# A change to a kernel

A Trainium2 kernel in Tile. Each change is traced through the code before it is run; then its result is given, and at the end why.

## The inputs

From the reference program:

~~~python
D_MODEL = 1024
BATCH = 1
SEQ = 512
DEPTH = 1
DEC_BATCH = 1
DEC_SEQ = 1024
PAST_LEN = 128
HEAD_DIM = 64
GRID_W = 64
Q_BLOCK = 128
ROPE_THETA = 10000.0
EPS = 1e-6
A_HEADS = D_MODEL // (2 * HEAD_DIM)
A_KV_HEADS = max(1, A_HEADS // 4)
A_WIDTH = A_HEADS * HEAD_DIM
A_KV = A_KV_HEADS * HEAD_DIM
B_HEADS = D_MODEL // (4 * HEAD_DIM)
B_QK = B_HEADS * 2 * HEAD_DIM
B_WIDTH = B_HEADS * 2 * HEAD_DIM
MIX_WIDTH = A_WIDTH + B_WIDTH
IN_SIZES = (A_WIDTH, A_KV, A_KV, A_WIDTH, B_QK, B_QK, B_WIDTH, B_WIDTH)
IN_WIDTH = sum(IN_SIZES)
IN_SPLITS = tuple(int(v) for v in np.cumsum(IN_SIZES)[:-1])
kernel_name = "hybrid_gqa_axial_diffattn_encoder"
_drawn_inputs = setup_inputs
def setup_inputs(seed: int = 0) -> dict:
    key = jax.random.key(seed)
    ks = jax.random.split(key, 14)
    f = jnp.float32
    nrm = lambda k, shape, s: jax.random.normal(k, shape, f) * s
    return {
        "x_prompt": nrm(ks[0], (BATCH, SEQ, D_MODEL), 1.0),
        "x_sample": nrm(ks[1], (DEC_BATCH, DEC_SEQ, D_MODEL), 1.0),
        "g_norm": 1.0 + nrm(ks[2], (DEPTH, D_MODEL), 0.02),
        "w_in": nrm(ks[3], (DEPTH, D_MODEL, IN_WIDTH), D_MODEL ** -0.5),
        "a_q_norm": 1.0 + nrm(ks[4], (DEPTH, HEAD_DIM), 0.02),
        "a_k_norm": 1.0 + nrm(ks[5], (DEPTH, HEAD_DIM), 0.02),
        "b_lambda_q1": nrm(ks[6], (DEPTH, HEAD_DIM), 0.1),
        "b_lambda_k1": nrm(ks[7], (DEPTH, HEAD_DIM), 0.1),
        "b_lambda_q2": nrm(ks[8], (DEPTH, HEAD_DIM), 0.1),
        "b_lambda_k2": nrm(ks[9], (DEPTH, HEAD_DIM), 0.1),
        "b_subln": 1.0 + nrm(ks[10], (DEPTH, 2 * HEAD_DIM), 0.02),
        "w_out": nrm(ks[11], (DEPTH, MIX_WIDTH, D_MODEL), MIX_WIDTH ** -0.5),
        "g_final": 1.0 + nrm(ks[12], (D_MODEL,), 0.02),
    }
def setup_inputs(seed=0):
    import zlib
    import numpy as np
    out = dict(_drawn_inputs(seed))
    spreads = {}
    factors = {'g_norm': 4.176,
     'a_q_norm': 8.0,
     'a_k_norm': 8.0,
     'b_lambda_q1': 6.512,
     'b_lambda_k2': 8.0,
     'b_subln': 23.872,
     'g_final': 8.354}
    for name, (base, spread) in spreads.items():
        noise = np.random.default_rng([zlib.crc32(name.encode()), seed]).standard_normal(out[name].shape)
        drawn = base * np.exp(spread * noise) if base else spread * noise
        out[name] = __import__('jax').numpy.asarray(drawn.astype(out[name].dtype))
    for name, factor in factors.items():
        out[name] = (out[name] * factor).astype(out[name].dtype)
    return out
~~~

## The kernel

This version passes the check below. Parts that the changes do not touch are left out, as marked.

~~~python
import heapq
import math
from contextlib import ExitStack
import numpy as np
import concourse.bass as bass
import concourse.tile as tile
from concourse import mybir
from concourse.masks import make_identity
from concourse._compat import with_exitstack
F16 = mybir.dt.float16
F32 = mybir.dt.float32
AF = mybir.ActivationFunctionType
ALU = mybir.AluOpType
AX = mybir.AxisListType
P = 128
D = 1024
KT = D // P
HD = 64
# ... lines 19 to 21 left out
NTS = 8
NT = NTP + NTS
COLS = {"qa": (0, 512), "kva": (512, 256), "ga": (768, 512), "qb": (1280, 512),
        "kb": (1792, 512), "vb": (2304, 512), "gb": (2816, 512)}
# ... lines 26 to 34 stand in the diff
FREE = {"PE": 19.6, "ACT": 16.0, "DVE": 17.6, "POOL": 12.0, "SP": 15.0}
class Op:
    def __init__(self, eng, dur, fn, deps, uses, kb):
        self.eng, self.dur, self.fn, self.kb = eng, dur, fn, kb
        self.deps = list({id(d): d for d in deps if d is not None}.values())
# ... lines 40 to 45 stand in the diff
class Plan:
    def __init__(self, rots):
        self.rots = rots
# ... lines 49 to 56 stand in the diff
            b.users.append(o)
        return o
    def lateness(self, order):
        for o in self.ops:
            o.succ, o.kids = [], []
        for o in self.ops:
            for d in o.deps:
                d.succ.append(o)
                d.kids.append(o)
        for rot, bufs in order.items():
            n = self.rots[rot]
            for a, b in zip(bufs, bufs[n:]):
                for u in a.users:
                    u.succ.append(b.first)
        state = {}
        stack = []
        for root in self.ops:
            if root.n in state:
                continue
            stack.append((root, iter(root.succ)))
            state[root.n] = 1
            while stack:
                o, it = stack[-1]
                nxt = next((s for s in it if s.n not in state), None)
                if nxt is not None:
                    state[nxt.n] = 1
                    stack.append((nxt, iter(nxt.succ)))
                    continue
# ... lines 85 to 91 stand in the diff
        left = {o.n: len(o.deps) for o in self.ops}
        ready_at = {}
        pending = {e: [] for e in ("PE", "ACT", "DVE", "POOL", "SP", "X")}
        for o in self.ops:
            o.start = o.fin = None
            if not left[o.n]:
                ready_at[o.n] = 0.0
                pending[o.eng].append(o)
# ... lines 100 to 106 stand in the diff
        heapq.heapify(events)
        def room(o, now):
            t = 0.0
            need = {}
            for b in o.uses:
                if id(b) not in taken:
                    need[b.rot] = need.get(b.rot, 0) + 1
                    k = len(heads[b.rot]) - self.rots[b.rot] + need[b.rot] - 1
                    if k >= 0:
                        old = heads[b.rot][k]
                        for u in old.users:
                            if u.fin is None:
                                return None
                            t = max(t, u.fin)
            return t
        while done < len(self.ops):
            if not events:
                stuck = [(o.eng, o.late, [b.rot for b in o.uses]) for e in pending.values() for o in e]
                raise RuntimeError(f"stuck after {done} of {len(self.ops)}: {stuck[:12]}")
# ... lines 126 to 131 stand in the diff
                for e in pending:
                    if free[e] > now + 1e-9:
                        continue
# ... lines 135 to 141 stand in the diff
                            continue
                        best = o
                    if best is None:
                        continue
                    o = best
                    pending[e].remove(o)
                    for b in o.uses:
                        if id(b) not in taken:
                            taken.add(id(b))
                            heads[b.rot].append(b)
                            b.first = o
                    o.start = now
                    if e == "SP":
                        free[e] = now + o.dur
# ... lines 156 to 162 stand in the diff
                    done += 1
                    again = True
# ... lines 165 to 173 stand in the diff
        for _ in range(3):
            order = self.schedule(order)
        for o in sorted(self.ops, key=lambda o: (o.start, o.n)):
            o.fn()
@with_exitstack
def kernel_body(ctx, tc, x_prompt, x_sample, g_norm, w_in, a_q_norm, a_k_norm,
                               lq1, lk1, lq2, lk2, b_subln, w_out, g_final, ropes, y_prompt, y_sample):
    nc = tc.nc
    ve, se, pe, ge, sy = nc.vector, nc.scalar, nc.tensor, nc.gpsimd, nc.sync
    const = ctx.enter_context(tc.tile_pool(name="const", bufs=1))
    keep = ctx.enter_context(tc.tile_pool(name="keep", bufs=1))
    tiny = ctx.enter_context(tc.tile_pool(name="tiny", bufs=6))
    dram = ctx.enter_context(tc.tile_pool(name="dram", bufs=1, space=bass.MemoryType.DRAM))
    ps_s = ctx.enter_context(tc.tile_pool(name="ps_s", bufs=2, space=bass.MemoryType.PSUM))
    ps_o = ctx.enter_context(tc.tile_pool(name="ps_o", bufs=2, space=bass.MemoryType.PSUM))
    ps_f = ctx.enter_context(tc.tile_pool(name="ps_f", bufs=2, space=bass.MemoryType.PSUM))
    big = ctx.enter_context(tc.tile_pool(name="big", bufs=NT))
    wp = ctx.enter_context(tc.tile_pool(name="wp", bufs=2))
    qp = ctx.enter_context(tc.tile_pool(name="qp", bufs=2))
    pp = ctx.enter_context(tc.tile_pool(name="pp", bufs=4))
# ... lines 194 to 207 left out
        ge.tensor_tensor(out=out, in0=in_, in1=mhalf[:, :n], op=ALU.pow)
# ... lines 209 to 211 left out
    ve.tensor_tensor(out=gn2, in0=gn, in1=gn, op=ALU.mult)
    xh = [None] * NT
    xl = [None] * NT
    kav = ctx.enter_context(tc.tile_pool(name="kav", bufs=1))
# ... lines 216 to 219 left out
    q_dram = [[dram.tile([P, 8, P], F16, name=f"qd{t}_{i}") for i in range(2)] for t in range(NT)]
    g_dram = [[dram.tile([P, 512], F32, name=f"gd{t}_{i}") for i in range(2)] for t in range(NT)]
    k_dram = [dram.tile([P, 8, 512], F16, name=f"kd{g}") for g in range(3)]
    v_dram = [dram.tile([P, 4, 256], F16, name=f"vd{t}") for t in range(NT)]
# ... lines 224 to 227 left out
    def cell(name, n=1):
        cst[name] = const.tile([P, n], F32, name="c_" + name)
        return cst[name]
    w4 = ctx.enter_context(tc.tile_pool(name="w4", bufs=4))
    rp = ctx.enter_context(tc.tile_pool(name="rp", bufs=2))
    p1a = ExitStack()
    tba = p1a.enter_context(tc.tile_pool(name="tba", bufs=1))
    class Block:
        pass
    def w_begin(nm, src, n, rowscale):
        b = Block()
# ... lines 239 to 245 stand in the diff
        return w_begin(nm, w_in[0][:, c0:c0 + n], n, gn)
    def w_fetch(b, chunks=range(4)):
        for h in chunks:
            if b.nm == "kva":
                if h % 2 == 0:
                    b.s4 = pp.tile([P, 4, 256], F32, name=f"wst_{b.nm}{h}", tag="p32")
                s2 = b.s4[:, 2 * (h % 2):2 * (h % 2) + 2, :]
            else:
                s2 = w4.tile([P, 2, 512], F32, name=f"wst_{b.nm}{h}", tag="w4")
            sy.dma_start(s2[:, :, :b.n], b.src[:, 2 * h:2 * h + 2, :])
            b.st += [s2[:, 0, :], s2[:, 1, :]]
    def w_squares(b, ks=range(KT), on_dve=()):
        n = b.n
        for k in ks:
            if k in on_dve:
                junk = tba.tile([P, 1024], F16, name="junkv")
                ve.scalar_tensor_tensor(junk[:, :n], b.st[k][:, :n], gn2[:, k:k + 1], b.st[k][:, :n],
                                        op0=ALU.mult, op1=ALU.mult, accum_out=b.ssum[:, k:k + 1])
            else:
                junk = (tba if b.nm in ("kva", "qa") else rp).tile([P, 1024], F16, name="junk", bufs=1)
# ... lines 266 to 270 left out
    def w_scale_1(b):
        nm = b.nm
        pool, tag = (ps_s, "S") if nm in ("kva", "qa") else (ps_f, "F")
        tot = pool.tile([P, KT], F32, name=f"tot_{nm}", tag=tag)
        pe.matmul(tot, ones, b.ssum, start=True, stop=True)
        t1 = tiny.tile([P, 1], F32, name="wt1")
        ve.tensor_reduce(t1, tot, axis=AX.X, op=ALU.add)
# ... lines 278 to 280 left out
        nm = b.nm
# ... lines 282 to 286 left out
        b.done = True
    def w_consts(b):
        nm = b.nm
        s = cst["s_" + nm]
        ve.reciprocal(cell("r_" + nm), s)
        if nm in ("qa", "kva"):
            ve.tensor_scalar(cell("eps_" + nm), s, EPS, s, op0=ALU.mult, op1=ALU.mult)
        if nm in ("ga", "gb"):
# ... lines 295 to 338 left out
        ge.tensor_tensor(out=ss[:, 0:1], in0=ss[:, 0:1], in1=ss[:, 1:2], op=ALU.add)
# ... lines 340 to 350 left out
    def x_turn(t):
        xT = big.tile([P, 2 * KT, P], F16, name=f"xT{t}", tag="big")
        sy.dma_start_transpose(xT, xs[t])
        xh[t] = xT[:, 0:KT, :]
        xl[t] = xT[:, KT:2 * KT, :]
# ... lines 356 to 358 left out
        for nm, vec in (("q", a_q_norm), ("k", a_k_norm)):
            gains[nm] = tba.tile([P, HD], F32, name="gain_" + nm)
            sy.dma_start(gains[nm], vec[0].partition_broadcast(P))
    def fetch_ropes():
# ... lines 363 to 366 left out
    def prepare_ropes():
        for nm in ("q", "k"):
            g = gains[nm]
            mx = cell("gmax_" + nm)
            sq = tba.tile([P, HD], F32, name="gsq_" + nm)
# ... lines 372 to 389 left out
        ve.tensor_tensor(out=gg, in0=cst["gmax_q"], in1=cst["gmax_k"], op=ALU.mult)
# ... lines 391 to 397 left out
    with tc.manual_schedule(engines=MS):
# ... lines 399 to 403 left out
        w_fetch(bq, (0,))
# ... lines 405 to 407 left out
        w_squares(bk, range(4, KT), on_dve=(5, 7))
        x_low(0)
        x_turn(0)
        w_fetch(bq, (1, 2, 3))
# ... lines 412 to 418 left out
        x_turn(1)
        w_split(bk, (4, 5, 6, 7))
        ps_k0 = ps_o.tile([P, 512], F32, name="pj_kva0", tag="O")
        for k in range(KT):
# ... lines 423 to 429 stand in the diff
        op("X", 0.001, lambda: None, uses=[b])
        return b
    def pe_op(dur, fn, deps=(), uses=()):
        return op("PE", dur, fn, deps, uses)
    x_buf = [None] * NT
    x_in = [None] * NT
    for t in range(2):
        x_buf[t] = held("big")
# ... lines 438 to 441 left out
    def plan_x(t):
        xr_b, xs_b = buf("p32"), buf("p16")
        x_buf[t] = buf("big")
        f = op("SP", 0.93, lambda: x_fetch(t), uses=[xr_b], kb=512)
        def square():
            xs[t] = p16p.tile([P, 2 * D], F16, name="xs", tag="p16")
            xrs[t] = tiny.tile([P, 1], F32, name="xss")
            se.activation(xs[t][:, D:2 * D], xr[t], AF.Square, accum_out=xrs[t])
        def rstd():
            ss = xrs[t]
            ge.tensor_scalar(ss, ss, 1.0 / D, EPS, op0=ALU.mult, op1=ALU.add)
            xrs[t] = tiny.tile([P, 1], F32, name="xrs")
            rsqrt_(xrs[t], ss)
        a = op("ACT", 1.24, square, [f], [xr_b, xs_b])
# ... lines 456 to 466 stand in the diff
                sq = tba.tile([P, HD], F32, name="gsq_" + nm)
                ve.tensor_tensor(out=sq, in0=gains[nm], in1=gains[nm], op=ALU.mult)
                ve.tensor_reduce(mx, sq, axis=AX.X, op=ALU.max)
                ve.tensor_scalar(mx, mx, 1e-36, None, op0=ALU.max)
        ri = {}
        def roots():
            for nm in ("q", "k"):
                ri[nm] = tiny.tile([P, 1], F32, name="gri")
                rsqrt_(ri[nm], cst["gmax_" + nm])
        gw = {}
        def scaled():
            for nm in ("k", "q"):
# ... lines 479 to 481 left out
                gw[nm] = tba.tile([P, HD], F32, name="gsw_" + nm)
# ... lines 483 to 489 left out
        def table(nm, n):
            fct = (gains if n == "ca" else gw)[nm]
            o = tba.tile([P, NTS, HD], F32, name=f"rope_{n}{nm}") if nm == "q" else rope_t[n]
            (ge if nm == "q" else ve).tensor_tensor(out=o, in0=rope_t[n],
# ... lines 494 to 496 left out
        b = op("POOL", 1.65, roots, [a])
        c = op("DVE", 1.9, scaled, [b])
        q1 = op("POOL", 1.3, lambda: table("q", "ca"), [f, c])
        q2 = op("POOL", 1.8, lambda: table("q", "sa"), [f, c])
        k1 = op("DVE", 0.7, lambda: table("k", "ca"), [q1])
# ... lines 502 to 507 stand in the diff
            for x in st:
# ... lines 509 to 515 stand in the diff
            sq.append(op("DVE" if on_dve else "ACT", 0.82 if on_dve else 0.9,
                         lambda k=k, d=(k,) if on_dve else (): w_squares(b, (k,), on_dve=d), [f[k // 2]], [st[k // 2]]))
        tot_b = buf("S")
        box = {}
        def total():
            box["tot"] = ps_s.tile([P, KT], F32, name=f"tot_{nm}", tag="S")
            pe.matmul(box["tot"], ones, b.ssum, start=True, stop=True)
        def total_2():
            box["t1"] = tiny.tile([P, 1], F32, name="wt1")
            ve.tensor_reduce(box["t1"], box["tot"], axis=AX.X, op=ALU.add)
            ve.tensor_scalar(box["t1"], box["t1"], 2.0 ** -20, 1e-30, op0=ALU.mult, op1=ALU.max)
        def ready():
            if nm == "wo1":
                b.gs = tiny.tile([P, KT], F32, name="wgs")
                ve.tensor_scalar(b.gs, rowf, cst["s_wo1"], None, op0=ALU.mult)
            else:
# ... lines 532 to 543 stand in the diff
                h = op("ACT", 0.71, lambda k=k: w_high(b, k), [r], [st[k // 2], w_b])
                split.append(op("DVE", 0.75, lambda k=k: w_low(b, k), [h], [st[k // 2], w_b]))
            w_ops[nm] = (r, split, w_b, b)
            return sq
        parked = []
        for k0 in range(0, KT, 2):
            x4_b = buf("x4")
            half = {}
            def park_high(k, half=half):
                if k % 2 == 0:
                    half["o"] = rp.tile([P, 2, 2, 512], F16, name="wpark", tag="x4")
# ... lines 555 to 564 left out
            for k in (k0, k0 + 1):
                prev = op("ACT", 0.71, lambda k=k, f=park_high: f(k), [r, prev], [st[k // 2], x4_b])
                los.append(op("DVE", 0.75, lambda k=k, f=park_low: f(k), [prev], [st[k // 2], x4_b]))
            parked.append(op("SP", 0.9, park_out, los, [x4_b], kb=512))
        w_b = buf("wp")
        def fetch():
            b.wh = wp.tile([P, KT, 512], F16, name="wh_wo1", tag="wh")
            b.wl = wp.tile([P, KT, 512], F16, name="wl_wo1", tag="wl")
            for k in range(0, KT, 4):
# ... lines 574 to 579 stand in the diff
    def plan_project(t, nm, pool="F"):
        n = COLS[nm][1]
        b = buf(pool)
        r, split, w_b, blk = w_ops[nm]
# ... lines 584 to 590 left out
        ops = []
        for k in range(KT):
            ops.append(pe_op(0.648 * n / 512, lambda k=k: step(k), [x_in[t], split[k]] + ops[-1:],
                             [b, x_buf[t], w_b]))
        return ops, b
    def head_sums(pv, nh, box, nm):
        box["sq"] = rp.tile([P, 8, HD], F32, name="sq", bufs=1)
        se.activation(box["sq"][:, :nh, :], pv, AF.Square)
    def head_var(nh, box, nm, eps):
        box["st"] = tiny.tile([P, nh], F32, name=nm + "st")
        ve.tensor_reduce(box["st"], box["sq"][:, :nh, :], axis=AX.X, op=ALU.add)
        ve.tensor_scalar(box["st"], box["st"], 1.0 / HD, cst[eps], op0=ALU.mult, op1=ALU.add)
# ... lines 603 to 605 left out
    def rope_mult(ps, nh, c, s, nsub, box):
        t1 = rp.tile([P, 8, HD], F32, name="t1")
        t2 = rp.tile([P, 8, HD], F32, name="t2")
        w = HD // nsub // 2
        if nsub == 1:
            pv = ps.rearrange("p h (b c) -> p h b c", b=2)
            tv = t2[:, :nh, :].rearrange("p h (b c) -> p h b c", b=2)
            cb = c.unsqueeze(1).broadcast_to([P, 2 * nh, w])
            sb = s.unsqueeze(1).broadcast_to([P, nh, w])
            ve.tensor_tensor(out=t1[:, :nh, :].rearrange("p h (b c) -> p (h b) c", b=2),
# ... lines 616 to 618 left out
        else:
            ve.tensor_tensor(out=t1[:, :nh, :], in0=ps, in1=c.unsqueeze(1).broadcast_to([P, nh, HD]),
                             op=ALU.mult)
            pv = ps.rearrange("p h (a b c) -> p h a b c", a=nsub, b=2)
            tv = t2[:, :nh, :].rearrange("p h (a b c) -> p h a b c", a=nsub, b=2)
            sv = s.rearrange("p (a b c) -> p a b c", a=nsub, b=2)
            for i in range(2):
                ve.tensor_tensor(out=tv[:, :, :, i, :], in0=pv[:, :, :, 1 - i, :],
# ... lines 627 to 636 stand in the diff
        ge.tensor_tensor(out=o[:, :nh, HD:P], in0=box["t1"][:, :nh, :], in1=o[:, :nh, 0:HD], op=ALU.subtract)
    k_in, v_in, q_in = [None] * NT, [None] * NT, {}
# ... lines 639 to 645 stand in the diff
            box["k"] = proj_ps["kva", t][:, 0:P].rearrange("p (h d) -> p h d", d=HD)
            se.copy(v_a[t][:, :, 0:HD], box["v"])
# ... lines 648 to 654 stand in the diff
        def turn():
            sy.dma_start_transpose(k_a[g][:, :, gi * P:(gi + 1) * P],
                                   box["o2"][:, 0, :2, :].rearrange("p h d -> p (h d)"))
        a = op("ACT", 0.25, vals, [last], [b])
        v_in[t] = op("DVE", 0.29, vals_low, [a], [b, va_b])
        s = op("ACT", 0.27, lambda: head_sums(box["k"], 2, box, "k"), [a], [b, sq_b])
        m = op("DVE", 0.55, lambda: head_var(2, box, "k", "eps_kva"), [s, w_ops["kva"][0]], [sq_b])
        r = op("POOL", 0.78, lambda: head_root(2, box, "k"), [m])
# ... lines 663 to 676 stand in the diff
        if nm == "qa":
            sq_b = buf("sq")
            def scales():
                ve.tensor_scalar(qsc[t], box["rs"], cst["gg"], None, op0=ALU.mult)
                ve.tensor_scalar(nqsc[t], qsc[t], -1.0, None, op0=ALU.mult)
            s = op("ACT", 0.59, lambda: head_sums(pv(), 8, box, "q"), [last], [b, sq_b])
            m = op("DVE", 1.0, lambda: head_var(8, box, "q", "eps_qa"), [s, w_ops["qa"][0]], [sq_b])
            r = op("POOL", 1.9, lambda: head_root(8, box, "q"), [m])
            qsc_in[t] = op("DVE", 0.75, scales, [r, gg_in])
            tabs, c, s_ = q_tables, "caq", "saq"
        else:
            tabs, c, s_ = [ropes_b_in], "cb", "sb"
        ro = op("DVE", 1.45, lambda: rope_mult(pv(), 8, rope_t[c][:, tt, :], rope_t[s_][:, tt, :], nsub, box),
# ... lines 690 to 697 stand in the diff
        def store():
            if nm == "kb":
# ... lines 700 to 708 stand in the diff
        vv = lambda: proj_ps["vb", t].rearrange("p (h d) -> p h d", d=P)
        def high():
            box["o"] = rp.tile([P, 2, 4, 256], F16, name="vt", tag="x4")[:, 0]
            se.copy(box["o"][:, :, 0:P], vv())
        def low():
            ve.tensor_tensor(out=box["o"][:, :, P:2 * P], in0=vv(), in1=box["o"][:, :, 0:P], op=ALU.subtract)
        h = op("ACT", 0.58, high, [last], [b, x4_b])
        lo = op("DVE", 0.69, low, [h], [b, x4_b])
        q_in["vb", t] = op("SP", 0.45, lambda: sy.dma_start(v_dram[t], box["o"]), [lo], [x4_b], kb=256)
    def post_g(t, nm, last, b):
        box = {}
        t1_b = buf("t1")
        def tanh():
            box["o"] = rp.tile([P, 512], F32, name="th", tag="t1")
            se.activation(box["o"], proj_ps[nm, t], AF.Tanh, scale=cst["hr_" + nm])
        def mult():
            ve.scalar_tensor_tensor(box["o"], box["o"], 1.0, proj_ps[nm, t], op0=ALU.add, op1=ALU.mult)
        h = op("ACT", 0.68, tanh, [last], [b, t1_b])
        lo = op("DVE", 0.68, mult, [h], [b, t1_b])
        q_in[nm, t] = op("SP", 0.45, lambda: sy.dma_start(g_dram[t][0 if nm == "ga" else 1], box["o"]), [lo],
# ... lines 729 to 735 left out
    bq_squares = plan_w("qa", bq, fetched=True)
# ... lines 737 to 740 left out
    seq = []
    posts = []
    post_kva(0, None, o_k0)
    for t in range(1, NT):
        ops, b = plan_project(t, "kva", "O")
# ... lines 746 to 748 left out
        ops, b = plan_project(u, "qa", "S" if u % 2 and u < 9 else "F")
        post_rows(u, "qa", ops[-1], b)
        seq += seq_k + ops
    ops, b = plan_project(NT - 1, "qa", "F")
    post_rows(NT - 1, "qa", ops[-1], b)
    seq += ops
    late = {}
    def change():
        p1a.close()
        late["ep"] = ctx.enter_context(tc.tile_pool(name="ep", bufs=2))
# ... lines 759 to 763 left out
            ab = ep.tile([P, 2, HD], F32, name=f"lq{i}", tag="sg")
# ... lines 765 to 767 left out
    def lambda_1():
        for i in range(2):
            at, bt = lam_box[i]
# ... lines 771 to 781 left out
        ve.tensor_tensor(out=nlam, in0=lam_box[1], in1=lam_box[0], op=ALU.subtract)
# ... lines 783 to 785 left out
        ve.tensor_tensor(out=bb, in0=bb, in1=nlam, op=ALU.max)
# ... lines 787 to 790 left out
    def fetch_late():
        ep = late["ep"]
        late["sub"] = ep.tile([P, 1], F32, name="subln", bufs=1)
        sy.dma_start(late["sub"], b_subln.rearrange("a p -> p a"))
        ropes_r = ropes.rearrange("j (t p) d -> j p t d", p=P)
        for i, n in ((2, "cb"), (3, "sb")):
            rope_t[n] = ep.tile([P, NTS, HD // 2], F32, name="rope_" + n, bufs=1)
            sy.dma_start(rope_t[n], ropes_r[i][:, :, HD // 2:HD])
        late["gfin"] = ep.tile([P, D], F32, name="gfin", bufs=1)
        sy.dma_start(late["gfin"], g_final.partition_broadcast(P))
    rowf = const.tile([P, KT], F32, name="rowf")
    def row_factors():
        ve.memset(rowf[:, 0:4], 1.0)
        ve.tensor_scalar(rowf[:, 4:8], late["sub"].broadcast_to([P, 4]), 1.0 - LAM_INIT, None, op0=ALU.mult)
    lam_b = [buf("sg"), buf("sg")]
    la = op("SP", 1.6, fetch_lambda, [swap], lam_b, kb=64)
# ... lines 807 to 809 left out
    le = op("ACT", 1.5, lambda_4, [ld])
    lam_in = op("DVE", 0.15, lambda_5, [le])
    ropes_b_in = op("SP", 1.6, fetch_late, [swap], kb=700)
    rowf_in = op("DVE", 0.25, row_factors, [ropes_b_in])
# ... lines 814 to 822 stand in the diff
                post_rows(t, nm, ops[-1], b)
            elif nm == "vb":
                post_v(t, ops[-1], b)
            else:
# ... lines 827 to 833 stand in the diff
        ts = TileState()
        ts.t, ts.half = t, half
        ts.T = 512 if t < NTP else 1024
        ts.kt0 = 0 if t < NTP else NTP
        ts.q_b, ts.o_b = buf("qp"), buf("O")
        ts.o = None
        def fetch():
            qd = q_dram[t][half]
            ts.q1 = qp.tile([P, 8, P], F16, name="q1")
            ts.q2 = qp.tile([P, 8, P], F16, name="q2")
# ... lines 844 to 846 left out
            ts.rs = tiny.tile([P, 8], F32, name="rs")
        ts.q_in = op("SP", 1.1, fetch, [q_in["qa" if half == 0 else "qb", t]], [ts.q_b], kb=512)
# ... lines 849 to 851 left out
    def plan_turn(st, dep, p_b, low_on):
        h_b, pT_b = buf("p16"), buf("pT")
        T = st["T"]
        big_ = T == 1024
        def high():
            st["o"] = p16p.tile([P, 2048], F16, name="p16")
            se.copy(st["o"][:, 0:T], st["p"][:, :T])
        def low():
            (ve if low_on == "DVE" else ge).tensor_tensor(out=st["o"][:, T:2 * T], in0=st["p"][:, :T],
                                                          in1=st["o"][:, 0:T], op=ALU.subtract)
        def turn():
            st["pT"] = pTp.tile([P, 16, P], F16, name="pT")
            sy.dma_start_transpose(st["pT"][:, 0:2 * T // P, :], st["o"][:, 0:2 * T])
# ... lines 865 to 871 stand in the diff
        st = {"T": 1024}
        s_b, p_b = buf("S"), buf("p32")
        def scores():
            st["S"] = ps_s.tile([P, 2, 512], F32, name="S", tag="S")
            for q, first in ((ts.q1, True), (ts.q2, False)):
                for j in range(2):
                    h = hs[j % n]
                    g = 0 if t < NTP else 1 + j
                    pe.matmul(st["S"][:, j, :], q[:, h, :], k_a[g][:, h // 4, :], start=first, stop=not first)
        def peak():
            S = st["S"]
            st["mx"] = tiny.tile([P, n], F32, name=f"mx{n}")
            ve.tensor_reduce(st["mx"], S if n == 2 else S.rearrange("p a b -> p (a b)"), axis=AX.X, op=ALU.max)
            st["nb"] = tiny.tile([P, n], F32, name=f"nb{n}")
            for j, h in enumerate(hs):
                ve.tensor_scalar(st["nb"][:, j:j + 1], st["mx"][:, j:j + 1], nqsc[t][:, h:h + 1], lna,
                                 op0=ALU.mult, op1=ALU.add)
# ... lines 889 to 908 left out
        tiles = range(0, NTP) if t < NTP else range(NTP, NT)
# ... lines 910 to 912 left out
        tr, pT_b = plan_turn(st, e, p_b, "DVE")
# ... lines 914 to 916 left out
    def plan_gate_a(ts, exps_, last):
        sg_b = buf("sg")
        def fetch():
# ... lines 920 to 925 left out
        def gate():
# ... lines 927 to 930 left out
        c = op("DVE", 0.69, lambda: ve.tensor_tensor(out=ts.g, in0=ts.o, in1=ts.g, op=ALU.mult), [b, last],
               [sg_b, ts.o_b])
# ... lines 933 to 957 left out
    def plan_b(ts, h):
        t, T = ts.t, ts.T
        st = {"T": T}
        tiles = range(0, NTP) if t < NTP else range(NTP, NT)
# ... lines 962 to 1030 left out
        tr, pT_b = plan_turn(st, r, p_bs[0], "POOL")
# ... lines 1032 to 1045 left out
    def plan_gate_b(ts, es, last):
        m_b, sg_b, sq_b, x4_b, mT_b = (buf(f"kav{ts.t % 2}"), buf("sg"), buf("sq"), buf("x4"), buf("mT"))
        ts.mT_b = mT_b
        def fetch():
            ts.m = kav.tile([P, D], F32, name="mixed", tag=f"kav{ts.t % 2}")
            sy.dma_start(ts.m[:, 0:512], m_dram[ts.t])
            ts.sg = late["ep"].tile([P, 4, P], F32, name="sgb", tag="sg")
            sy.dma_start(ts.sg, g_dram[ts.t][1].rearrange("p (h d) -> p h d", d=P))
        def square():
            ts.sq = rp.tile([P, 4, P], F32, name="sqb", tag="sq", bufs=1)
# ... lines 1056 to 1083 left out
        def turn():
            ts.mT = late["ep"].tile([P, 2 * KT, P], F16, name="mT")
            sy.dma_start_transpose(ts.mT, ts.ms)
        def undo():
            ts.usr = tiny.tile([P, 1], F32, name="musr")
            ve.reciprocal(ts.usr, ts.sc)
        def undo_2():
            ts.us = tiny.tile([P, 2], F32, name="mus")
            for hf in range(2):
                ge.tensor_scalar(ts.us[:, hf:hf + 1], ts.usr, cst[f"r_wo{hf}"], None, op0=ALU.mult)
        f = op("SP", 1.0, fetch, [m_in[ts.t], q_in["gb", ts.t], swap], [m_b, sg_b], kb=512)
        a = op("ACT", 0.6, square, [last], [ts.o_b, sq_b])
        e = op("POOL", 0.5, floor, es + [w_ops["vb"][0]])
        s = op("DVE", 0.68, sums, [a], [sq_b])
        r = op("POOL", 2.8, root, [s, e, f, w_ops["gb"][0]], [sg_b])
        m = op("DVE", 0.69, mix, [r], [ts.o_b, sg_b, m_b])
        n = op("ACT", 1.24, norm, [m], [m_b, x4_b])
# ... lines 1101 to 1107 stand in the diff
        t = ts.t
        xr_b = buf("w4")
        last = t == NT - 1
        res = {}
        def fetch():
# ... lines 1113 to 1119 stand in the diff
            w_b, split, blk = w_ops[f"wo{hf}"][2], w_ops[f"wo{hf}"][1], w_ops[f"wo{hf}"][3]
            c = slice(c0, c0 + n)
            key = hf, c0
            def step(k, key=key, blk=blk, c=c):
                if k == 0:
                    res[key] = ps_f.tile([P, 512], F32, name="po", tag="F")
                ps = res[key]
                mh, ml = ts.mT[:, k, :], ts.mT[:, KT + k, :]
                pe.matmul(ps[:, c], mh, blk.wh[:, k, c], start=(k == 0), stop=False)
                pe.matmul(ps[:, c], mh, blk.wl[:, k, c], start=False, stop=False)
                pe.matmul(ps[:, c], ml, blk.wh[:, k, c], start=False, stop=(k == KT - 1))
            ops = []
            for k in range(KT):
                ops.append(pe_op(0.648 * n / 512, lambda k=k, f=step: f(k), [ts.m_turned, split[k]] + ops[-1:],
                                 [b, ts.mT_b, w_b]))
            allops += ops
            def add(key=key, c=c, hf=hf):
                x = ts.xr[:, 512 * hf + c.start:512 * hf + c.stop]
                ve.scalar_tensor_tensor(x, res[key][:, c], ts.us[:, hf:hf + 1], x, op0=ALU.mult, op1=ALU.add)
            adds.append(op("DVE", 0.74 if n == 512 else 0.48, add, [ops[-1], ts.us_in, f], [b, xr_b]))
# ... lines 1140 to 1143 left out
                    junk = rp.tile([P, 1024], F16, name="junk", bufs=1)
# ... lines 1145 to 1171 left out
            e3 = op("DVE", 0.35, lambda: ve.tensor_scalar(ts.xr[:, 512:768], ts.xr[:, 512:768], ts.yrs, None,
                                                          op0=ALU.mult), [e1], [xr_b])
# ... lines 1174 to 1176 left out
            junk = rp.tile([P, 1024], F16, name="junk", bufs=1)
# ... lines 1178 to 1184 left out
        g = op("POOL", 2.36, lambda: ge.tensor_tensor(out=ts.xr, in0=ts.xr, in1=late["gfin"], op=ALU.mult), [a], [xr_b])
        s = op("DVE", 0.75, lambda: ve.tensor_scalar(ts.xr, ts.xr, ts.yrs, None, op0=ALU.mult), [g, r], [xr_b])
# ... lines 1187 to 1190 left out
        ts = begin_tile(t, 0)
        us = [plan_a(ts, hs) for hs in ([(h, h + 1) for h in range(0, 8, 2)] if t < NTP else [(h,) for h in range(8)])]
        plan_gate_a(ts, [u[2] for u in us], us[-1][1])
# ... lines 1194 to 1196 left out
    for t in range(NT):
        ts = begin_tile(t, 1)
        us = [plan_b(ts, h) for h in range(4)]
        plan_gate_b(ts, [e for u in us for e in u[2]], us[-1][1])
        fillers += plan_out(ts)
        units += [(u, RATE_P if t < NTP else RATE_S) for u in us]
    rest = list(fillers)
    debt = 0.0
    for i in range(len(units) + LAG):
        if i < len(units):
            (ss, v, es), rate = units[i]
            seq += ss
        if i >= LAG:
            seq.append(units[i - LAG][0][1])
        debt += rate
        while debt >= 1 and rest:
            seq.append(rest.pop(0))
            debt -= 1
    seq += rest
    now = FREE["PE"]
# ... lines 1217 to 1228 stand in the diff
        "b_lambda_q2", "b_lambda_k2", "b_subln", "w_out", "g_final"]
_OUTS = [((1, 512, 1024), "float32"), ((1, 1024, 1024), "float32")]
def _rope_tables():
    f = np.float32
# ... lines 1233 to 1242 left out
def kernel(**inputs):
# ... lines 1244 to 1251 left out
    for name, a in ins.items():
        arrays[f"in_{name}_dram"] = a
        args.append(nc.dram_tensor(f"in_{name}_dram", a.shape, _mybir.dt.from_np(a.dtype), kind="ExternalInput").ap())
    for i, (shape, dtype) in enumerate(_OUTS):
        dt = _mybir.dt.from_np(np.dtype(dtype))
        args.append(nc.dram_tensor(f"out_{i}_dram", shape, dt, kind="ExternalOutput").ap())
# ... lines 1258 to 1261 left out
~~~

## The check

Each version is built for the chip and then run in the instruction-level simulator with its race detector on. The run must end, and the outputs must be finite and agree with the reference within bounds. A version can fail by a data race, a semaphore race, a deadlock, NaN or inf, wrong values, a read of memory that it has not written, or a refusal by the build. The simulator fills memory that was never written with NaN and refuses most reads of bytes that still belong to an earlier tile. Tile gives a tile its slot at its first write; tiles of one tag take their slots in the order in which the code first writes them, while other ready work may be reordered; a deadlock over slots is found when the kernel is built.

## Change 1, to the kernel above

~~~diff
--- before.py
+++ after.py
@@ -26,9 +26,9 @@
 LAG = 4
 NW = 16
 NW2 = 6
-RATE_A = 5.2
+RATE_A = 4.95
 RATE_P = 4.0
-RATE_S = 4.8
+RATE_S = 4.6
 ET = mybir.EngineType
 ALL = {ET.PE, ET.Activation, ET.DVE, ET.Pool, ET.SP}
 MS = {ET.PE, ET.Activation, ET.DVE, ET.SP}
@@ -40,6 +40,7 @@
         self.uses = list(uses)
         self.succ, self.late, self.want = [], 1e9, None
         self.start = self.fin = None
+        self.soon = 1e9
 class Buf:
     def __init__(self, rot):
         self.rot, self.users, self.first = rot, [], None
@@ -49,8 +50,8 @@
         self.ops = []
     def buf(self, rot):
         return Buf(rot)
-    def op(self, eng, dur, fn, deps=(), uses=(), kb=0):
-        o = Op(eng, dur, fn, deps, uses, kb)
+    def op(self, eng, dur, fn, deps=(), uses=(), kb=0, turn=False):
+        o = Op(eng, dur, fn, deps, uses, kb if turn else kb / 2)
         o.n = len(self.ops)
         self.ops.append(o)
         for b in o.uses:
@@ -85,7 +86,7 @@
                 stack.pop()
                 lag = o.dur + 0.1 if o.eng != "SP" else 2.0 + o.kb / 195.0 + 0.6
                 late = min([s.late for s in o.succ], default=1e6) - lag
-                o.late = late if o.want is None else min(o.want, late) if o.eng != "PE" else o.want
+                o.late = late if o.want is None else o.want
     def schedule(self, order):
         self.lateness(order)
         heads = {r: [] for r in self.rots}
@@ -100,7 +101,8 @@
         busy = {b: [] for b in self.rots}
         free = dict(FREE, X=0.0)
         pipe = 0.0
-        done = 0
+        done = at = 0
+        wanted = sorted((o for o in self.ops if o.want is not None and o.eng == "PE"), key=lambda o: o.want)
         now = min(free.values())
         taken = set()
         events = sorted(set(free.values()))
@@ -126,6 +128,9 @@
             now = heapq.heappop(events)
             while events and events[0] <= now + 1e-9:
                 heapq.heappop(events)
+            while at < len(wanted) and wanted[at].start is not None:
+                at += 1
+            ahead = wanted[at].want if at < len(wanted) else 1e9
             again = True
             while again:
                 again = False
@@ -135,7 +140,7 @@
                     best = None
                     for o in pending[e]:
                         r = ready_at[o.n]
-                        if r > now + 1e-9 or best is not None and o.late >= best.late:
+                        if r > now + 1e-9 or best is not None and o.late >= best.late or 1e5 > o.late > ahead + o.soon:
                             continue
                         t = room(o, now)
                         if t is None or t > now + 1e-9:
@@ -156,7 +161,7 @@
                         pipe = max(pipe, now) + o.kb / 195.0
                         o.fin = pipe + 2.0
                     else:
-                        free[e] = now + max(o.dur - 0.08, 0.001)
+                        free[e] = now + (o.dur if e == "PE" else max(o.dur - 0.08, 0.001))
                         o.fin = now + o.dur + 0.07
                     heapq.heappush(events, free[e])
                     heapq.heappush(events, o.fin)
@@ -165,9 +170,9 @@
                     for s in o.kids:
                         left[s.n] -= 1
                         if left[s.n] == 0:
-                            ready_at[s.n] = max(d.fin for d in s.deps)
+                            ready_at[s.n] = max(d.fin - 0.07 * (d.eng == s.eng) for d in s.deps)
                             pending[s.eng].append(s)
-                            heapq.heappush(events, max(now, ready_at[s.n]))
+                            heapq.heappush(events, max(now + 1e-6, ready_at[s.n]))
         return heads
     def emit(self):
         order = {}
@@ -239,7 +244,7 @@
         b.nm, b.src, b.n, b.rowscale = nm, src.rearrange("(k p) c -> p k c", p=P), n, rowscale
         b.st = []
         b.done = False
-        b.ssum = tiny.tile([P, KT], F32, name="wss")
+        b.ssum = const.tile([P, KT], F32, name="wss_" + nm)
         return b
     def block(nm):
         c0, n = COLS[nm]
@@ -423,7 +428,8 @@
             project_step(ps_k0, 0, (bk.wh, bk.wl), 256, k)
         warm(NW2)
     plan = Plan({"S": 2, "O": 2, "F": 2, "big": NT, "wp": 2, "qp": 2, "p32": 4, "p16": 3, "pT": 4, "w4": 4,
-                 "x4": 2, "t1": 2, "t2": 2, "sq": 1, "kav0": 1, "kav1": 1, "sg": 2, "mT": 2})
+                 "x4": 2, "t1": 2, "t2": 2, "sq": 1, "kav0": 1, "kav1": 1, "sg": 2, "mT": 2,
+                 "xa": 2, "xk": 2})
     op, buf = plan.op, plan.buf
     def held(rot):
         b = buf(rot)
@@ -456,11 +462,11 @@
         r = op("POOL", 0.9, rstd, [a])
         h = op("ACT", 1.14, lambda: x_high(t), [r], [xr_b, xs_b])
         lo = op("DVE", 1.3, lambda: x_low(t), [h], [xr_b, xs_b])
-        x_in[t] = op("SP", 2.3, lambda: x_turn(t), [lo], [xs_b, x_buf[t]], kb=512)
+        x_in[t] = op("SP", 2.3, lambda: x_turn(t), [lo], [xs_b, x_buf[t]], kb=512, turn=True)
     gains_in = op("SP", 0.6, fetch_gains, kb=64)
     tba_ops = []
     def plan_ropes():
-        f = op("SP", 0.8, fetch_ropes, [bq_squares[-1]], kb=512)
+        f = op("SP", 0.8, fetch_ropes, bq_squares, kb=512)
         def squares():
             for nm in ("q", "k"):
                 mx = cell("gmax_" + nm)
@@ -502,6 +508,9 @@
         k2 = op("DVE", 0.7, lambda: table("k", "sa"), [q2])
         return c, [q1, q2], [k1, k2]
     w_ops = {}
+    wo1_box = []
+    chain = []
+    wp_chain = []
     def plan_w(nm, b, fetched=None, gate=()):
         st = [buf("w4") for _ in range(4)]
         if fetched:
@@ -509,7 +518,11 @@
                 op("X", 0.001, lambda: None, uses=[x])
             f = [None] * 4
         else:
-            f = [op("SP", 0.93, lambda h=h: w_fetch(b, (h,)), gate, [st[h]], kb=512) for h in range(4)]
+            f = []
+            for h in range(4):
+                f.append(op("SP", 0.93, lambda h=h: w_fetch(b, (h,)), list(gate) + chain[-1:], [st[h]], kb=512))
+                f[-1].soon = 100.0
+                chain.append(f[-1])
         sq = []
         for k in range(KT):
             on_dve = nm == "qa" and k in (3, 5, 7)
@@ -532,12 +545,13 @@
                 w_scale_2(b)
             w_consts(b)
         a = pe_op(0.35, total, sq, [tot_b])
-        a.tot = nm
         c = op("DVE", 0.31, total_2, [a], [tot_b])
         d = op("POOL", 0.55, lambda: rsqrt_(cell("s_" + nm), box["t1"]), [c])
         dep = [d] + [w_ops[x][0] for x in {"ga": ["kva"], "qb": ["kb"]}.get(nm, [])]
         w_b = buf("wp")
-        r = op("DVE", 0.6, ready, dep, [] if nm == "wo1" else [w_b])
+        r = op("DVE", 0.6, ready, dep + ([] if nm == "wo1" else wp_chain[-1:]), [] if nm == "wo1" else [w_b])
+        if nm != "wo1":
+            wp_chain.append(r)
         split = []
         if nm != "wo1":
             for k in range(KT):
@@ -574,6 +588,7 @@
                 sy.dma_start(b.wh[:, k:k + 4], wo_dram[:, 0, k:k + 4])
                 sy.dma_start(b.wl[:, k:k + 4], wo_dram[:, 1, k:k + 4])
         g = op("SP", 1.7, fetch, parked, [w_b], kb=2048)
+        wo1_box.append(g)
         w_ops[nm] = (r, [g] * KT, w_b, b)
         return sq
     proj_ps = {}
@@ -627,10 +642,15 @@
                                  in1=sv[:, :, i, :].unsqueeze(1).broadcast_to([P, nh, nsub, w]),
                                  op=ALU.mult)
         box["t1"], box["t2"] = t1, t2
-    def rope_add(nh, box):
-        ge.tensor_tensor(out=box["t1"][:, :nh, :], in0=box["t1"][:, :nh, :], in1=box["t2"][:, :nh, :], op=ALU.add)
-    def rows_high(nh, box):
-        box["o2"] = rp.tile([P, 2, 8, P], F16, name="qk", tag="x4")
+    def rope_add(nh, box, eng):
+        eng.tensor_tensor(out=box["t1"][:, :nh, :], in0=box["t1"][:, :nh, :], in1=box["t2"][:, :nh, :], op=ALU.add)
+    def rows_high(nh, box, kind="x4"):
+        if kind == "x4":
+            box["o2"] = rp.tile([P, 2, 8, P], F16, name="qk", tag="x4")
+        elif kind == "xa":
+            box["o2"] = tba.tile([P, 2, 8, P], F16, name="qka", bufs=2)
+        else:
+            box["o2"] = tba.tile([P, 1, 2, P], F16, name="kka", bufs=2)
         se.copy(box["o2"][:, 0, :nh, 0:HD], box["t1"][:, :nh, :])
     def rows_low(nh, box):
         o = box["o2"][:, 0]
@@ -639,7 +659,7 @@
     ka_b, va_b = buf("kav0"), buf("kav1")
     def post_kva(t, last, b):
         box = {}
-        sq_b, t1_b, t2_b, x4_b = buf("sq"), buf("t1"), buf("t2"), buf("x4")
+        sq_b, t1_b, t2_b, x4_b = buf("sq"), buf("t1"), buf("t2"), buf("xk")
         tt, g, gi = t if t < NTP else t - NTP, t // 4, t % 4
         def vals():
             box["v"] = proj_ps["kva", t][:, P:2 * P].rearrange("p (h d) -> p h d", d=HD)
@@ -648,7 +668,7 @@
         def vals_low():
             ve.tensor_tensor(out=v_a[t][:, :, HD:P], in0=box["v"], in1=v_a[t][:, :, 0:HD], op=ALU.subtract)
         def scale_rows():
-            rope_add(2, box)
+            rope_add(2, box, ge)
             r = box["t1"]
             ge.tensor_tensor(out=r[:, :2, :], in0=r[:, :2, :],
                              in1=box["rs"].unsqueeze(2).broadcast_to([P, 2, HD]), op=ALU.mult)
@@ -663,14 +683,15 @@
         ro = op("DVE", 0.6, lambda: rope_mult(box["k"], 2, rope_t["cak"][:, tt, :], rope_t["sak"][:, tt, :], 2, box),
                 [a] + k_tables, [b, t1_b, t2_b])
         ad = op("POOL", 1.0, scale_rows, [ro, r], [t1_b, t2_b])
-        h = op("ACT", 0.3, lambda: rows_high(2, box), [ad], [t1_b, x4_b])
+        h = op("ACT", 0.3, lambda: rows_high(2, box, "xk"), [ad], [t1_b, x4_b])
         lo = op("POOL", 0.43, lambda: rows_low(2, box), [h], [t1_b, x4_b])
-        k_in[t] = op("SP", 0.4, turn, [lo], [x4_b, ka_b], kb=80)
-        tba_ops.append(ro)
+        k_in[t] = op("SP", 0.4, turn, [lo], [x4_b, ka_b], kb=80, turn=True)
+        tba_ops.extend((ro, k_in[t]))
     def post_rows(t, nm, last, b):
         box = {}
         nsub = 2 if nm == "qa" else 1
-        t1_b, t2_b, x4_b = buf("t1"), buf("t2"), buf("x4")
+        kind = "xa" if nm == "qa" and t % 2 else "x4"
+        t1_b, t2_b, x4_b = buf("t1"), buf("t2"), buf(kind)
         tt = t if t < NTP else t - NTP
         pv = lambda: proj_ps[nm, t].rearrange("p (h d) -> p h d", d=HD)
         extra = []
@@ -690,8 +711,12 @@
                 [last] + tabs, [b, t1_b, t2_b])
         if nm == "qa":
             tba_ops.append(ro)
-        ad = op("POOL", 1.46, lambda: rope_add(8, box), [ro], [t1_b, t2_b])
-        h = op("ACT", 0.61, lambda: rows_high(8, box), [ad], [t1_b, x4_b])
+        if nm == "qa":
+            ad = op("DVE", 0.69, lambda: rope_add(8, box, ve), [ro], [t1_b, t2_b])
+            tba_ops.append(ad)
+        else:
+            ad = op("POOL", 1.46, lambda: rope_add(8, box, ge), [ro], [t1_b, t2_b])
+        h = op("ACT", 0.61, lambda: rows_high(8, box, kind), [ad], [t1_b, x4_b])
         lo = op("POOL", 1.28, lambda: rows_low(8, box), [h], [t1_b, x4_b])
         def turn():
             sy.dma_start_transpose(box["o2"][:, 1], box["o2"][:, 0].rearrange("p h d -> p (h d)"))
@@ -700,9 +725,11 @@
                 sy.dma_start(k_dram[t // 4][:, :, (t % 4) * P:(t % 4 + 1) * P], box["o2"][:, 1])
             else:
                 sy.dma_start(q_dram[t][0 if nm == "qa" else 1], box["o2"][:, 1])
-        tr = op("SP", 1.27, turn, [lo], [x4_b], kb=256)
+        tr = op("SP", 1.27, turn, [lo], [x4_b], kb=256, turn=True)
         st = op("SP", 0.4, store, [tr], [x4_b], kb=256)
         q_in[nm, t] = st
+        if kind == "xa":
+            tba_ops.append(st)
     def post_v(t, last, b):
         box = {}
         x4_b = buf("x4")
@@ -814,9 +841,10 @@
     wo_dram = dram.tile([P, 2, KT, 512], F16, name="wo1d")
     fillers = []
     for nm in ("ga", "vb", "kb", "qb", "gb"):
-        plan_w(nm, block(nm), gate=[bq_squares[-1]])
-        if nm == "kb":
+        plan_w(nm, block(nm), gate=bq_squares)
+        if nm == "vb":
             bw = w_begin("wo1", w_out[0][:, 512:1024], 512, rowf)
+            plan_w("wo1", bw, gate=[rowf_in])
         for t in range(NT):
             ops, b = plan_project(t, nm)
             if nm in ("kb", "qb"):
@@ -827,7 +855,7 @@
                 post_g(t, nm, ops[-1], b)
             fillers += ops
     plan_w("wo0", w_begin("wo0", w_out[0][:, 0:512], 512, rowf), gate=[rowf_in])
-    plan_w("wo1", bw, gate=[rowf_in])
+    wo1_box[0].deps.append(wp_chain[-1])
     class TileState:
         pass
     def begin_tile(t, half):
@@ -865,7 +893,7 @@
         d_low = {("DVE", True): 1.3, ("DVE", False): 0.73, ("POOL", True): 2.15, ("POOL", False): 1.16}
         a = op("ACT", 1.04 if big_ else 0.61, high, [dep], [p_b, h_b])
         c = op(low_on, d_low[low_on, big_], low, [a], [p_b, h_b])
-        return op("SP", 2.3 if big_ else 1.23, turn, [c], [h_b, pT_b], kb=512 if big_ else 256), pT_b
+        return op("SP", 2.3 if big_ else 1.23, turn, [c], [h_b, pT_b], kb=512 if big_ else 256, turn=True), pT_b
     def plan_a(ts, hs):
         t = ts.t
         n = len(hs)
@@ -1101,7 +1129,7 @@
         n2 = op("POOL", 1.6, norm_2, [n])
         h = op("ACT", 1.15, lambda: se.activation(ts.ms[:, 0:D], ts.m, AF.Copy, scale=ts.sc), [n2], [m_b, x4_b])
         lo = op("DVE", 1.28, low, [h], [m_b, x4_b])
-        ts.m_turned = op("SP", 2.3, turn, [lo], [x4_b, mT_b], kb=512)
+        ts.m_turned = op("SP", 2.3, turn, [lo], [x4_b, mT_b], kb=512, turn=True)
         u = op("DVE", 0.16, undo, [n2])
         ts.us_in = op("POOL", 1.3, undo_2, [u, w_ops["wo0"][0], w_ops["wo1"][0]])
     def plan_out(ts):
@@ -1113,7 +1141,9 @@
             ts.xr = w4.tile([P, D], F32, name="xres", tag="w4")
             sy.dma_start(ts.xr, rows(x_prompt, x_sample, t))
             ts.ss = tiny.tile([P, 3], F32, name="yss3")
-        f = op("SP", 0.93, fetch, uses=[xr_b], kb=512)
+        f = op("SP", 0.93, fetch, chain[-1:], [xr_b], kb=512)
+        f.soon = 15.0
+        chain.append(f)
         allops, adds, squares = [], [], []
         for hf, c0, n in ((0, 0, 512), (1, 0, 256), (1, 256, 256)) if last else ((0, 0, 512), (1, 0, 512)):
             b = buf("F")
@@ -1217,12 +1247,6 @@
     for o in seq:
         o.want = now
         now += o.dur
-    for o in plan.ops:
-        if o.eng == "PE" and o.want is None:
-            nxt = {"qa": 0}.get(o.tot)
-            first = w_ops[o.tot][1][0]
-            user = next(x for x in seq if first in x.deps)
-            o.want = max(user.want - 20.0, FREE["PE"])
     with tc.manual_schedule(engines=ALL):
         plan.emit()
 _INS = ["x_prompt", "x_sample", "g_norm", "w_in", "a_q_norm", "a_k_norm", "b_lambda_q1", "b_lambda_k1",
~~~

### Trace

1. The diff in order:
- The rates change, and every `Op` gains `soon` (1e9 by default).
- `op` halves `kb` for a transfer that is not a turn.
- `lateness` gives `o.want` to any op that has one.
- `schedule` adds `wanted`, `ahead` and a skip test, charges PE the full `dur`, makes same-engine readiness 0.07 earlier and moves one event.
- `b.ssum` goes from `tiny` tag `wss` to `const`, under one name per block.
- The plan gains rotations `xa` and `xk`, 2 each.
- `plan_ropes` and the weight gates wait on all of `bq_squares`.
- `chain` orders the `w4` fetches, and `wp_chain` orders the `ready` ops that take `wp` slots.
- `rope_add` and `rows_high` take an engine or a kind. `qka` [128,2,8,128] and `kka` [128,1,2,128] in F16 come from `tba`, bufs 2.
- `tba_ops` grows.
- `wo1` is planned right after `vb`, and its `wp` load depends on the last `ready`.
- `plan_out`'s fetch joins `chain`. The loop that read `a.tot` goes, and so does `a.tot`.

2. Do the new tiles keep the shapes their readers use? For `kka`, `rows_high(2, box, "xk")` writes `[:, 0, :2, 0:HD]`. `rows_low` writes `o[:, :nh, HD:P]` with `o = box["o2"][:, 0]`, and `turn` reads `[:, 0, :2, :]`. All 2x128 elements are written before the transpose, and dimension 1 is only indexed at 0. For `qka`, `[:, 0]` is filled by both halves over 8 heads, the transpose writes `[:, 1]`, and `store` reads `[:, 1]`. No unwritten byte is read.

3. Do the plan and Tile rotate these alike? `xa` is used only for `nm == "qa" and t % 2`: t = 1, 3, 5, 7, 9, 11. With 2 slots, t = 5 takes t = 1's slot, and `room` requires every user of that buffer, `st` included, to have a `fin`. `kka` at t = 2 waits on `k_in[0]` in the same way. The tile counts, 2 and 2, agree with `"xa": 2, "xk": 2`. `x4` loses users and gains none.

4. Does `p1a.close()` come while `qka` or `kka` is still live? `tba_ops` receives `k_in[t]` for every kva tile and `st` for each `xa` tile. `st` follows `tr`, `lo` and `h`. All are appended before `change` is planned, since `post_rows(NT - 1, "qa", ...)` precedes it. The deps of `swap` itself are left out; `tba_ops` is the list they would be built from. After the close `kb` and `qb` have kind `x4`, so no tile comes from a closed pool. `junkv` and `junk` in `tba` are used by the qa squares: `fetch_ropes` now waits on all of them, `q1` and `q2` wait on `f`, and every qa `ro` waits on `q_tables`. That path is tighter than before.

5. Engine legality: `rope_add(8, box, ve)` reads `t1` and `t2` in SBUF and writes `t1`, which VectorE may do. Both inputs start at partition 0, so the two-quadrant case does not arise. The kva path passes `ge`, again SBUF only.

6. Is `b.ssum` safe? Names run `wss_kva`, `wss_qa`, `wss_ga`, `wss_vb`, `wss_wo1`, `wss_kb` and so on, each made once. Each tile is 32 bytes per partition. `w_squares` writes all eight columns before `total` reads them. With one slot per block, `bw`'s `ssum` takes no rotating slot at its first write.

7. Does the earlier `wo1` make a dependency cycle? Its fetches wait on `rowf_in`, then `ropes_b_in`, then `swap`, which rests on the qa and kva posts and the qa squares. The `chain` order is ga, vb, wo1, kb, qb, gb, wo0, then output rows. So kb waits on wo1's fetches, which wait on `swap`, and nothing for `swap` needs kb. `wo1_box[0].deps.append(wp_chain[-1])` adds wo0's `ready`; that rests on wo0's fetches and on earlier `ready` ops, none of which needs `g`. `left` and `kids` are built from `deps` inside `schedule` and `lateness`, so the late append counts. No cycle.

8. Slots for `w4`: wo1's four buffers are freed after the `park_high` and `park_low` ops, which need `x4`. `x4` users at that time are the posts of vb, qa or ga-era work, which finish by themselves. The `x4` buffers of `plan_gate_b` come later: qb needs kb's fetches, and those need wo1's `w4` buffers released, so wo1's parks precede every half-1 tile. Output row fetches come after all weight fetches in `chain`, so an `xr` tile cannot occupy a slot that a weight still needs.

9. Slots for `wp`: kva and qa hold two. `ready` for ga needs kva's projections finished, vb needs qa's, and so on in chain order; wo0 and then wo1 come last. The last prior users are projections, and none of their inputs needs the new slot. In the old code a later `ready` could overtake; now it cannot.

10. Can the skip `1e5 > o.late > ahead + o.soon` starve a fetch? `ahead` is the smallest `want` not yet started. An op on the dependency path to that PE op has `late` below its `want`, so it is not skipped. All other ops have `soon = 1e9`. For weights, `total` needs all eight squares, so a `split` exists only once all four chunks are in; a half-fetched block cannot hold an F slot. For output rows, `add` needs `f` and holds F. On the first pass `order` is empty and nothing with a `want` follows `add` on the printed edges, so `f.late` is far above 1e5 and is not skipped. On later passes `lateness` links each F buffer's users to the first op of the buffer two later, so `f.late` lies below that op's `want`; once that op is `ahead`, `f` is free. When all have started, `ahead` is 1e9. The hold ends, unless a changed order between passes makes an odd case; the printed lines show none.

11. Does emission keep order? A same-engine dependent may start at `d.fin - 0.07`, which is `d.start + dur`, still later than its producer's start. The sort by `(o.start, o.n)` thus issues producers first, and reuse starts at or after each `u.fin`. Tile derives the semaphores from that trace, DMA completions and transpose exclusivity included. `tiny` tags outside the plan are a weaker point: six slots against in-flight heads bounded mostly by the 2 S, 2 F and 2 O slots, and `wgs` needs few at once.

12. The removed tail: `a.tot` had no other printed reader, and `total` now takes `late` from its successors. A PE op without `want` is allowed by `o.late = late if o.want is None else o.want`.

13. Space: `qka` adds 2 x 4096 = 8192 bytes, `kka` 2 x 512 = 1024, and `const` under 300. The growth sits in `tba`, which is closed before `ep` opens; `ep` holds at least `mT` 8192, `sg` 4096, `gfin` 4096 and `cb`/`sb` 2048. The full total cannot be formed, as pool lines are left out. The Trainium skill puts the usable size near 208 KiB.

14. Weighing: no fault was followed to the end. The riskiest new access is the `qka` write and its store while `tba` waits to close, and `tba_ops.append(st)` closes it. What remains possible is space in phase one, or a stuck plan from the hold. The forecast is a pass.

Verdict before the run: it passes the check (chance of passing: 79 in 100).

### Result

The version passed the check. It also gave the right result on a Trainium2 chip.

## Why change 1 passed

A near version deadlocked:

~~~text
DeadlockException: Deadlock detected!
Tile junk_424 (needed by I-425, InstActivation from kernel.py::271) is waiting for a slot of tag 'junk' (without tag= or offset=, a tile's tag is its name) of pool 'tba' (bufs=1); all of that tag's slots are held by rope_sa_419.
If the tiles on a line above must be live at the same time, raise bufs= for their tag or give some of them another tag.
  line 1282, in kernel: with _tile.TileContext(nc, schedule_with_timeline_sim=True) as tc:
~~~

From that version to this one:

~~~diff
--- before.py
+++ after.py
@@ -245,5 +245,5 @@
         b.st = []
         b.done = False
-        b.ssum = tiny.tile([P, KT], F32, name="wss")
+        b.ssum = const.tile([P, KT], F32, name="wss_" + nm)
         return b
     def block(nm):
@@ -467,5 +467,5 @@
     tba_ops = []
     def plan_ropes():
-        f = op("SP", 0.8, fetch_ropes, [bq_squares[-1]], kb=512)
+        f = op("SP", 0.8, fetch_ropes, bq_squares, kb=512)
         def squares():
             for nm in ("q", "k"):
@@ -842,5 +842,5 @@
     fillers = []
     for nm in ("ga", "vb", "kb", "qb", "gb"):
-        plan_w(nm, block(nm), gate=[bq_squares[-1]])
+        plan_w(nm, block(nm), gate=bq_squares)
         if nm == "vb":
             bw = w_begin("wo1", w_out[0][:, 512:1024], 512, rowf)
~~~

The weakest point is a `tba` slot the plan does not model. The qa squares on ACT take `junk` from `tba` with `bufs=1`, and those on DVE take `junkv`, but their ops list only `st[k // 2]` as a use, so `room` cannot order them against the rope tables; only dependencies can.

In the near version `fetch_ropes` depended on `bq_squares[-1]` alone. That is k = 7, which `k in (3, 5, 7)` puts on DVE and which writes `junkv`, while k = 0, 1, 2, 4 and 6 run on ACT and write `junk`. One engine's last square does not wait for the other's, so the fetch could be emitted first. The message shows the result: `junk_424`, needed by an InstActivation, waits for tag `junk` of `tba`, all held by `rope_sa_419`. That `rope_sa` takes this tag is known from the message; its allocation is left out. Its release likely rests on later table ops.

With `fetch_ropes, bq_squares, kb=512` every square must have a `fin` in the plan before the fetch starts, so all `junk` writes are emitted earlier. The other two changed lines, the `wss` tile and the weight gates, do not touch this tag. The rule comes from the message, and from the setting that tiles of one tag are first written in code order.

The old kernel also had `[bq_squares[-1]]` and passed; no printed line ordered it, so likely its modelled timing did.

The trace in hindsight. Step 4 decided it by noting that `fetch_ropes` "now waits on all of them". It treats this as a matter of closing `p1a`; the slot that `junk` shares with `rope_sa` is not seen, so the real risk is met only in part. Step 14 names the `qka` write as riskiest, but the near run broke at `junk`.

Step 11 is false where it says `d.fin - 0.07`, "which is `d.start + dur`": for SP, `o.fin = pipe + 2.0`, so it is the pipe time plus 1.93. The start still follows the producer's, so the conclusion stands.

The result settles step 13's space doubt and step 10's stuck-plan doubt. Steps 4 and 7 rested on the left-out deps of `swap`.

To carry over. When a rescheduling change reorders ops, check each tile whose slot the plan does not list in `uses`: a new user of a one-slot tag that keeps the slot, as `rope_sa` does here, should depend on all earlier users in the plan, on whichever engine they run (or take another tag), not on the last op in a list, which may not use that tag at all.
